# A change to a kernel

A Trainium2 kernel in raw Bass. Each change is traced through the code before it is run; then its result is given, and at the end why.

## The inputs

From the reference program:

~~~python
D_MODEL = 1024
BATCH = 1
SEQ = 256
DEPTH = 2
DEC_BATCH = 8
DEC_SEQ = 4
PAST_LEN = 2048
PAGE_SIZE = 128
D_MIX = D_MODEL
D_A = D_MIX // 4
D_B = D_MIX // 4
D_C = D_MIX // 4
D_D = D_MIX - D_A - D_B - D_C
CONV_A_W = 31
CONV_C_W = 3
CHUNK = 128
N_HEADS_B = 4
HD_B = D_B // N_HEADS_B
POOL_WINDOWS = (2, 4, 8, 16)
N_POOL_GROUPS = 4
POOL_GC = D_D // N_POOL_GROUPS
POOL_PAST = 15
D_IN = 2 * D_A + 2 * D_B + 3 * D_C + D_D
SPLIT_POINTS = (D_A, 2 * D_A, 2 * D_A + D_B, 2 * D_A + 2 * D_B, 2 * D_A + 2 * D_B + D_C,
                2 * D_A + 2 * D_B + 2 * D_C, 2 * D_A + 2 * D_B + 3 * D_C)
D_FF = (7 * D_MODEL) // 2
N_EXPERTS = 8
TOP_K = 2
MOE_BLOCK = 128
N_DENSE = (DEPTH + 1) // 2
N_MOE = DEPTH // 2
ALPHA = (2.0 * DEPTH) ** 0.25
BETA = (8.0 * DEPTH) ** -0.25
LN_EPS = 1e-5
kernel_name = "hymba_conv_gmlp_pool_deepnorm_decode"
~~~

The reference program's inputs, by name, type and shape:

~~~text
x_prompt: float32 [1, 256, 1024]
x_sample: float32 [8, 4, 1024]
state_conv_a: float32 [2, 8, 30, 256]
state_conv_c: float32 [2, 8, 2, 256]
state_pool_d: float32 [2, 8, 15, 256]
ln_in_g: float32 [1024]
ln_in_b: float32 [1024]
w_in: float32 [2, 1024, 2048]
conv_a_w: float32 [2, 31, 256]
conv_a_b: float32 [2, 256]
ln_a_g: float32 [2, 256]
ln_a_b: float32 [2, 256]
ln_v_g: float32 [2, 256]
ln_v_b: float32 [2, 256]
w_s: float32 [2, 4, 128, 128]
b_s: float32 [2, 4, 128]
conv_c_w: float32 [2, 3, 256]
w_pool: float32 [2, 4, 64, 64]
pool_scale: float32 [2, 256]
w_out: float32 [2, 1024, 1024]
ln_mix_g: float32 [2, 1024]
ln_mix_b: float32 [2, 1024]
w_ff_gate: float32 [1, 1024, 3584]
w_ff_up: float32 [1, 1024, 3584]
w_ff_down: float32 [1, 3584, 1024]
w_router: float32 [1, 1024, 8]
w_e_gate: float32 [1, 8, 1024, 3584]
w_e_up: float32 [1, 8, 1024, 3584]
w_e_down: float32 [1, 8, 3584, 1024]
ln_ffn_g: float32 [2, 1024]
ln_ffn_b: float32 [2, 1024]
~~~

## The kernel

This version passes the check below. Parts that the changes do not touch are left out, as marked.

~~~python
from contextlib import ExitStack
import numpy as np
import concourse.bass as bass
from concourse import mybir
ALU = mybir.AluOpType
ACT = mybir.ActivationFunctionType
AX_X = mybir.AxisListType.X
F32 = mybir.dt.float32
F32R = mybir.dt.float32r
I32 = mybir.dt.int32
U32 = mybir.dt.uint32
P = 128
DEPTH, D_MODEL, SEQ, DEC_BATCH, DEC_SEQ = 2, 1024, 256, 8, 4
N_SAMPLE = DEC_BATCH * DEC_SEQ
TOKENS = SEQ + N_SAMPLE
KB = D_MODEL // P
MB = 2
# ... lines 18 to 22 left out
D_FF, N_EXPERTS = 3584, 8
# ... lines 24 to 26 left out
TT = 3
TC = TOKENS + 2
XW = 304
TILE_ROWS = [P, P, TOKENS - 2 * P]
# ... lines 31 to 41 left out
W = 128
# ... lines 43 to 71 left out
    at = 2 * KB + layer * VEC_LAYER
# ... lines 73 to 78 left out
    at = 0
# ... lines 80 to 84 left out
def build(nc, t_in, t_out):
    ctx = ExitStack()
    with ctx:
        def sb(name, shape, dt=F32):
            return ctx.enter_context(nc.sbuf_tensor(name, shape, dt))
        def sem(name):
            return ctx.enter_context(nc.semaphore(name))
# ... lines 92 to 94 left out
        x_hi = sb("x_hi", [P, KB, XW], F32R)
        x_lo = sb("x_lo", [P, KB, XW], F32R)
        ad_hi = sb("ad_hi", [P, 2 * TOKENS], F32R)
        ad_lo = sb("ad_lo", [P, 2 * TOKENS], F32R)
        h_at = (nc.sbuf_base + 31) // 32 * 32
        h = sb("h", [P, KB, TOKENS])
        assert h_at + 2 * 4 * KB * W <= nc.sbuf_base
        r = sb("r", [P, KB, TOKENS])
        ybuf = sb("ybuf", [P, KB * TOKENS])
        ext_at = (nc.sbuf_base + 31) // 32 * 32
# ... lines 105 to 107 left out
        assert ext_at + 2 * 4 * KB * W <= nc.sbuf_base
        work_at = (nc.sbuf_base + 31) // 32 * 32
        work = sb("work", [P, FB * TOKENS])
        assert nc.sbuf_base == work_at + 4 * FB * TOKENS
# ... lines 112 to 114 left out
        odd_at = nc.sbuf_base + (P - nc.sbuf_base) % 512
        ws_t = sb("ws_t", [P, DEPTH, HEADS, CHUNK])
        ws_s = sb("ws_s", [N_SAMPLE, DEPTH, HEADS, N_SAMPLE])
        assert odd_at + 2 * 4 * GB * W <= nc.sbuf_base
        num_at = (nc.sbuf_base + 4 * TT * W + 31) // 32 * 32
        bs = sb("bs", [P, DEPTH, MB, TOKENS])
# ... lines 121 to 128 stand in the diff
        w_router = sb("w_router", [P, KB, N_EXPERTS])
        rstd_at = (nc.sbuf_base + 31) // 32 * 32
        rstd_bc = sb("rstd_bc", [P, TC])
        assert nc.sbuf_base == rstd_at + 4 * TC
        scat = nc.alloc_sbuf_tensor_at("scat0", [P, TOKENS], F32R, offset=rstd_at)
        var_tok = sb("var_tok", [P, TT])
        rstd_tok = sb("rstd_tok", [P, TT])
# ... lines 136 to 138 left out
        x_rows = nc.alloc_sbuf_tensor_at("x_rows", [P, 2, D_MODEL], F32, offset=h_at)
        r_tok = nc.alloc_sbuf_tensor_at("r_tok", [P, TT, D_MODEL], F32, offset=h_at + 2 * 4 * D_MODEL)
        token_rows = nc.dram_tensor("token_rows", [TT * P + TABLED * W, D_MODEL], F32, kind="Internal").ap()
        bank = [ctx.enter_context(nc.psum_tensor(f"bank{i}", [P, 512], F32)) for i in range(8)]
        def part(buf, at, *dims):
            n = int(np.prod(dims))
            v = buf[:, at:at + n]
            if len(dims) == 2:
                v = v.rearrange("p (a b) -> p a b", a=dims[0])
            if len(dims) == 3:
                v = v.rearrange("p (a b c) -> p a b c", a=dims[0], b=dims[1])
            return v, at + n
        at = 0
        acc_a_w, at = part(work, at, MB, TC)
        sig_w, at = part(work, at, MB, TC)
        gv_w, at = part(work, at, MB, TC)
        gu_w, at = part(work, at, MB, TC)
        cc_w, at = part(work, at, MB, TC)
        acc_a, sig, gv, gu, cc = (v[:, :, 0:TOKENS] for v in (acc_a_w, sig_w, gv_w, gu_w, cc_w))
        vn, at = part(work, at, MB, TOKENS)
        sq_s, at = part(work, at, MB, TOKENS)
        acc_c, at = part(work, at, MB, LEN_C)
        sum_a, at = part(work, at, MB, LEN_D)
        sum_b, at = part(work, at, MB, LEN_D)
        v_tok, at = part(work, at, TT, MB * P)
        acc_p, at = part(work, at, MB, SEQ)
        last_prod, at = part(work, at, SEQ)
# ... lines 166 to 183 left out
        r_sum_ffn, _ = part(ybuf, sum_at, TOKENS)
# ... lines 185 to 187 left out
        at = 0
        gate_e, at = part(work, at, 2, GC)
        sel_w, _ = part(bs[:, :, :, :].rearrange("p l b t -> p (l b t)"), 0, TT, W)
        def over_work(name, shape):
            nonlocal at
            t = nc.alloc_sbuf_tensor_at(name, shape, F32R, offset=work_at + 4 * at)
            at += int(np.prod(shape[1:]))
            assert at <= FB * TOKENS
# ... lines 196 to 199 left out
        at = 0
# ... lines 201 to 203 left out
        xs_hi, xs_lo = slots_of(x_hi), slots_of(x_lo)
        y_hi = [nc.alloc_sbuf_tensor_at(f"y_hi{e}", [P, KB, W], F32R, offset=o) for e, o in enumerate((ext_at, h_at))]
        y_lo = [nc.alloc_sbuf_tensor_at(f"y_lo{e}", [P, KB, W], F32R, offset=o + 4 * KB * W)
                for e, o in enumerate((ext_at, h_at))]
        y_rows = [nc.alloc_sbuf_tensor_at(f"y_rows{e}", [P, D_MODEL], F32, offset=ext_at + 4 * D_MODEL * e) for e in range(2)]
        mix_rows = [[x_rows[:, 0, :], x_rows[:, 1, :]], [y_rows[0][:, :], y_rows[1][:, :]], [x_rows[:, 0, :], x_rows[:, 1, :]]]
        tok_rows = [x_rows[:, 0, :], x_rows[:, 1, :], r_tok[:, 2, :]]
        scat = [scat, nc.alloc_sbuf_tensor_at("scat1", [P, TOKENS], F32R, offset=-(-pool_at // 128) * 128)]
        odd_hi = nc.alloc_sbuf_tensor_at("odd_hi", [P, GB * W], F32R, offset=odd_at)
        odd_lo = nc.alloc_sbuf_tensor_at("odd_lo", [P, GB * W], F32R, offset=odd_at + 4 * GB * W)
# ... lines 214 to 229 stand in the diff
        row_stats, at = part(ybuf, at, TT, 12)
        row_mean_var, at = part(ybuf, at, TT, 2)
        less_mean_rstd, at = part(ybuf, at, TT)
        logit_bias, at = part(ybuf, at, TT, N_EXPERTS)
        top_value, at = part(ybuf, at, TT, 8)
        top_index, at = part(ybuf, at, TT, 8)
        top_index = top_index.bitcast(U32)
        top_no, at = part(ybuf, at, TT, 2)
        chosen_wide, at = part(ybuf, at, 4 * N_EXPERTS)
        chosen = chosen_wide[:, 0:TT * N_EXPERTS].rearrange("p (t e) -> p t e", t=TT)
        cand_pos, at = part(ybuf, at, TT, CAND)
        cand_gate, at = part(ybuf, at, TT, CAND)
        col, at = part(ybuf, at, 8, TT)
        row_sum, at = part(ybuf, at, 2 * TT)
        less_mean, at = part(ybuf, at, TT)
        sq_sum, at = part(ybuf, at, TT)
        halves, at = part(ybuf, at, TT, 2)
        carrier, at = part(ybuf, at, 3 * TT)
        counts, at = part(ybuf, at, N_EXPERTS)
        is_extra, at = part(ybuf, at, CAND)
        extra_rank, at = part(ybuf, at, CAND)
        picked, at = part(ybuf, at, MAX_EXTRA, CAND)
        tmp, at = part(ybuf, at, max(MAX_EXTRA, CAND) * CAND)
        tab_f, at = part(ybuf, at, 1 + MAX_EXTRA)
        assert at <= KB * TOKENS
# ... lines 255 to 258 left out
        ident = const("ident")
        before = const("before")
# ... lines 261 to 283 left out
        proj_ready, r_ready, r_summed = sem("proj_ready"), sem("r_ready"), sem("r_summed")
        gate_ready, up_ready, silu_done, act_done = (sem("gate_ready"), sem("up_ready"),
                                                     sem("silu_done"), sem("act_done"))
        down_chunk = sem("down_chunk")
        st_a, st_c, st_d, st_v, st_y = sem("st_a"), sem("st_c"), sem("st_d"), sem("st_v"), sem("st_y")
        router_set, bias_logits = sem("router_set"), sem("bias_logits")
        logits_ready, logits_out, logits_turned = sem("logits_ready"), sem("logits_out"), sem("logits_turned")
        r_turned, tok_stats, mix_var, mix_rstd = sem("r_turned"), sem("tok_stats"), sem("mix_var"), sem("mix_rstd")
        mean_rstd_ready, tok_full, x_full = sem("mean_rstd_ready"), sem("tok_full"), sem("x_full")
        gb_in, rows_scaled, top_diff = sem("gb_in"), sem("rows_scaled"), sem("top_diff")
# ... lines 294 to 300 stand in the diff
        y_rows_free = sem("y_rows_free")
        mix_rows_in = [sem(f"mix_rows_in{t}") for t in range(TT)]
        rows_mixed, y_turned, y_even, y_odd = sem("rows_mixed"), sem("y_turned"), sem("y_even"), sem("y_odd")
        less_mean_done, tok_sq, tok_var = sem("less_mean_done"), sem("tok_sq"), sem("tok_var")
        tok_rstd, tok_normed = sem("tok_rstd"), sem("tok_normed")
        slot_row_ready, x_rows_in = sem("slot_row_ready"), sem("x_rows_in")
        route, tanh_done, chosen_ready, pos_ready = (sem("route"), sem("tanh_done"),
# ... lines 308 to 373 left out
        SCATTER_BANKS = [6, 7, 1, 2, 3, 0]
# ... lines 375 to 381 left out
        D_ORDER = [0, 6, 7, 4, 5, 2, 3, 1]
# ... lines 383 to 388 left out
        def _(sp):
# ... lines 390 to 436 left out
        def _(pe):
            mm = nc.tensor.matmul
# ... lines 439 to 480 left out
            def pair_sums(name, x, sq, pair, pair_sq, use):
                n = LNS.index(name)
                pe.wait_ge(pair, use)
                mm(bank[MEAN_BANK[name]][:, 0:TOKENS], ones[:, :], x, start=True, stop=True).then_inc(ln_mean, 1)
# ... lines 485 to 503 left out
            def first_k(name, outs):
                pe.wait_ge(in_hi_done, in_cuts(name) + 1)
                for out, c, at in outs:
                    for n, w in enumerate((w_hi, w_lo)):
                        mm(out, w[cut_no(c) % SPLIT][:, at:at + P], x_hi[:, 0, 0:TC], start=(n == 0), stop=False,
                           skip_group_check=True)
                pe.wait_ge(in_lo_done, in_cuts(name) + 1)
                for out, c, at in outs:
                    mm(out, w_hi[cut_no(c) % SPLIT][:, at:at + P], x_lo[:, 0, 0:TC], start=False, stop=False,
                       skip_group_check=True)
            def z_first_chunk(c0, i, norm=None):
# ... lines 515 to 519 left out
                for turn, (w, x) in enumerate(order):
# ... lines 521 to 528 left out
                    for k in range(KB):
# ... lines 530 to 535 left out
                        for n in range(FPC * i, FPC * (i + 1)):
                            at = k * FPC * P + Z_BLOCKS[n] % FPC * P
                            last = mm(bank[n][:, 0:TC], w_slots[w][:, at:at + P], x_parts[x][:, k, 0:TC],
                                      start=(turn == 0 and k == 0), stop=(turn == 2 and k == KB - 1),
                                      skip_group_check=True)
# ... lines 541 to 583 left out
            def mixer(layer, c0, norm):
# ... lines 585 to 630 left out
                def project(d, j):
                    c = c1 + j
                    for kk in range(FPC):
                        k = Y_ORDER[j * FPC + kk]
                        at = kk * D_MODEL + d * P
                        last = mm(bank[(6 + d) % 8][:, 0:TOKENS], ring[c % SLOTS][:, at:at + P], y[:, k, :],
                                  start=(j == 0 and kk == 0), stop=(j == KB // FPC - 1 and kk == FPC - 1),
                                  skip_group_check=True)
# ... lines 639 to 652 left out
                if layer:
                    pe.wait_ge(router_set, 4)
# ... lines 655 to 662 left out
                for j in range(3):
                    project(D_ORDER[7], j).then_inc(w_out_done, 1)
# ... lines 665 to 670 left out
                norm = ln_sums(f"mix{layer}", r, sq_l, lambda b: pe.wait_ge(r_ready, 2 * KB * layer + KB))
# ... lines 672 to 727 left out
            norm = ln_sums("ffn0", r, sq_l, lambda b: pe.wait_ge(r_ready, KB + b + 1))
            next(norm)
            c, norm = mixer(1, c, norm)
            def turn_rows(half):
                pe.wait_ge(r_ready, 2 * KB + (5 if half else KB))
                for t in range(TT):
                    rows = TILE_ROWS[t]
                    for j in range(4):
                        last = nc.tensor.transpose(bank[TURN_BANKS[half][t]][0:rows, j * P:(j + 1) * P],
                                                   r[:, 4 * half + j, t * P:t * P + rows], ident)
# ... lines 738 to 760 stand in the diff
            mm(bank[7][:, 0:32], before[:, :], chosen_wide[:, 0:32], start=True, stop=False, skip_group_check=True)
            for t in range(1, TT + 1):
                last = mm(bank[7][:, 8 * t:32], ones[:, :], chosen_wide[:, 0:32 - 8 * t], start=False, stop=(t == TT),
                          skip_group_check=True)
            last.then_inc(pos_ready, 1)
            keep_warm(1, 4)
            def first_bank(k):
                return bank[k // 2][:, k % 2 * 2 * W:(k % 2 + 1) * 2 * W]
            def gather_first():
                pe.wait_ge(pad_ready, 2)
                for half in range(2):
                    for t in range(TT):
# ... lines 773 to 775 left out
                        for k in range(4 * half, 4 * half + 4):
                            mm(first_bank(k), h_tok_hi[:, t, k * P:(k + 1) * P], sel[:, t, :],
                               start=(t == 0 and k % 2 == 0), stop=False, skip_group_check=True)
                    for k in range(4 * half, 4 * half + 4):
                        for t in range(TT):
                            pe.wait_ge(h_tok_lo_done, TT * half + t + 1)
                            last = mm(first_bank(k), h_tok_lo[:, t, k * P:(k + 1) * P], sel[:, t, :], start=False,
                                      stop=(t == TT - 1 and k % 2 == 1), skip_group_check=True)
# ... lines 784 to 810 left out
            def parts(out, hi, lo, w_at, columns, first, last):
                slot = (CUT0 + w_at) % SPLIT
                for n, (x, w) in enumerate(((hi, w_hi), (hi, w_lo), (lo, w_hi))):
                    ins = mm(out, x, w[slot][:, columns], start=(first and n == 0), stop=(last and n == 2),
                             skip_group_check=True)
# ... lines 816 to 825 left out
            def item(i, e, x_from, after, x_next=None, tabled=False):
# ... lines 827 to 895 left out
                for q in range(2):
                    for n, (t, half) in enumerate(SCATTERED):
# ... lines 898 to 900 left out
                        out, to = bank[SCATTER_BANKS[n]][0:rows, :], scat[q][:, t * P:t * P + rows]
                        mm(out, to, y_hi[q][:, 4 * half:4 * half + 4, :], start=(q == 0), stop=False, skip_group_check=True)
                        last = mm(out, to, y_lo[q][:, 4 * half:4 * half + 4, :], start=False, stop=(q == 1),
                                  skip_group_check=True)
# ... lines 905 to 925 left out
        def _(act):
            A = nc.scalar.activation
# ... lines 928 to 930 left out
            def ln_squares(name, x, sq):
                for b in range(LN_BLOCKS[name]):
                    act.wait_ge(ln_xc, LN_AT[name] + b + 1)
                    A(sq[:, b, :], x[:, b, :], ACT.Square).then_inc(ln_sq, 1)
# ... lines 935 to 948 left out
            def cut(c):
# ... lines 950 to 957 left out
                A(w_hi[n % SPLIT][:, :], ring[c % SLOTS][:, :], ACT.Copy).then_inc(hi_done, 1)
            def bias_parts(bias):
                A(x_hi[:, :, TOKENS:TOKENS + 1], vec[:, bias:bias + KB].unsqueeze(2), ACT.Copy).then_inc(bias_hi, 1)
            def scaled_hi(name, x, g, first=0, last=KB):
                for b in range(first, last):
                    act.wait_ge(ln_xc, LN_AT[name] + b + 1)
                    A(x_hi[:, b, 0:TOKENS], x[:, b, :], ACT.Copy, scale=vec[:, g + b:g + b + 1]).then_inc(in_hi_done, 1)
# ... lines 965 to 969 left out
            def mixer(layer, c0):
# ... lines 971 to 993 left out
                def side_prods(n):
                    tap = DVE_TAPS + n
                    for b in range(MB):
                        if n == 0:
                            to = acc_p[:, b, :]
                        else:
                            to = tap_prod[n % 2][b]
                        if n >= 3:
                            act.wait_ge(side_sum, MB * (SIDE_TAPS - 1) * layer + MB * (n - 3) + b + 1)
                        A(to, ext_a[:, b, tap:tap + SEQ], ACT.Copy, scale=v_at("conv_a_w", layer, tap * MB + b)).then_inc(side_prod, 1)
# ... lines 1004 to 1032 left out
                A(v_tok[:, 0:2, :], bank[6][:, :].rearrange("p (t n) -> p t n", t=2), ACT.Copy).then_inc(v_tok_act, 1)
                act.wait_ge(v_turned, 2 * layer + 2)
                A(v_tok[0:N_SAMPLE, 2, :], bank[7][0:N_SAMPLE, 0:MB * P], ACT.Copy).then_inc(v_tok_act, 1)
# ... lines 1036 to 1058 left out
            A(w_hi[0][:, 0:CH // 2], ring[0][:, 0:CH // 2], ACT.Copy).then_inc(half_hi, 1)
# ... lines 1060 to 1069 left out
            def hidden_hi(f):
# ... lines 1071 to 1073 left out
                A(ad_hi[:, f % 2 * TOKENS:(f % 2 + 1) * TOKENS], act_d[:, f, :], ACT.Copy).then_inc(act_hi_done, 1)
# ... lines 1075 to 1077 left out
            for g in range(GROUPS):
                for f in range(FPC * g, FPC * (g + 1)):
                    act.wait_ge(gate_scaled, f + 1)
                    A(gate_d[:, f % 2, :], gate_d[:, f % 2, :], ACT.Silu,
# ... lines 1082 to 1093 left out
                if g == 1:
                    act.wait_ge(up_ready, FB)
                    bias_parts(vec_at("ln_ffn_b", 0))
                if g:
                    cut(DOWN_AT + g + 2)
            scaled_hi("ffn0", r, vec_at("ln_ffn_g", 0))
# ... lines 1100 to 1108 stand in the diff
                rows = TILE_ROWS[t]
                A(tok_rows[t][0:rows, half * 512:(half + 1) * 512], bank[TURN_BANKS[half][t]][0:rows, :], ACT.Identity,
                  scale=rstd_tok[0:rows, t:t + 1], bias=less_mean_rstd[0:rows, t:t + 1]).then_inc(tok_full, 1)
            def row_hi(t, half):
                rows = TILE_ROWS[t]
                A(h_tok_hi[0:rows, t, half * 512:(half + 1) * 512], bank[TURN_BANKS[half][t]][0:rows, :], ACT.Identity,
# ... lines 1115 to 1121 stand in the diff
            for t in range(TT):
                row_hi(t, 1)
            for t in range(TT):
                row_full(t, 1)
            def first_full(q):
                act.wait_ge(gathered, q + 1)
                if q >= 2:
                    act.wait_ge(x_lo_done, q - 1)
                for k in range(2):
                    last = A(gate_e[:, q % 2, k * 2 * W:(k + 1) * 2 * W],
# ... lines 1132 to 1134 left out
            def pair_hi(p, q):
                act.wait_ge(gathered, 4 * p + q + 1)
                A(xs_hi[:, :, 2 * q:2 * q + 2, :], bank[2 + q % 2][:, :].rearrange("p (k e n) -> p e k n", k=2, e=2),
                  ACT.Copy).then_inc(x_hi_done, 1)
            def tokens_full(n, half):
                act.wait_ge(gathered, 4 * PAIRS + 2 * (n - N_EXPERTS) + half + 1)
                for k in range(4):
                    last = A(gate_e[:, half, k * W:(k + 1) * W], bank[4 + half][:, k * W:(k + 1) * W], ACT.Identity,
# ... lines 1143 to 1149 left out
            A(col[:, 2, :], col[:, 2, :], ACT.Tanh, scale=0.5).then_inc(tanh_done, 1)
            for s in (st_a, st_c, st_d):
                act.wait_ge(s, 64 * DEPTH)
            def table_result(i):
                act.wait_ge(chunk_done, i * CPI + SPLIT + CPI)
                act.wait_ge(y_rows_free, i + 1)
                for half in range(2):
                    A(y_rows[i % 2][:, 512 * half:512 * half + 512], bank[4 + half][:, :], ACT.Copy).then_inc(y_out, 1)
            def item(i, e, after, x_next=None, n_items=None, tabled=False, held=False):
                for p in range(CPI + 1):
                    for kind, g in before_split(p):
                        if kind == "silu":
# ... lines 1162 to 1164 left out
                            A(gate_e[:, g % 2, :], bank[2 * (g % 2)][:, :], ACT.Silu).then_inc(e_silu, 1)
                        if kind == "parts":
                            act.wait_ge(a_turned, i * E_GROUPS + g + 1)
                            A(a_hi[g % 2], bank[6][:, :].rearrange("p (f n) -> p f n", f=GB),
                              ACT.Copy).then_inc(a_hi_done, 1)
                    if CUT_AHEAD <= p < CPI:
                        item_arrived(act, i, p)
                        act.wait_ge(chunk_done, i * CPI + p + 1)
                        A(w_hi[(CUT0 + p) % SPLIT][:, :], ring[(START + p) % SLOTS][:, :], ACT.Copy).then_inc(hi_done, 1)
# ... lines 1174 to 1178 left out
                def cut_next():
                    for p in range(CUT_AHEAD):
                        item_arrived(act, i + 1, p)
                        act.wait_ge(chunk_done, i * CPI + CPI + p + 1)
                        A(w_hi[(CUT0 + p) % SPLIT][:, :], ring[(START + p) % SLOTS][:, :], ACT.Copy).then_inc(hi_done, 1)
# ... lines 1184 to 1193 left out
                for half in range(2):
                    A(y_hi[e][:, 4 * half:4 * half + 4, :], bank[4 + half][:, :].rearrange("p (k n) -> p k n", k=4),
                      ACT.Copy, scale=slot_gate[:, e:e + 1]).then_inc(y_hi_done, 1)
# ... lines 1197 to 1219 left out
        def _(dve):
# ... lines 1221 to 1232 left out
            def cut(c):
# ... lines 1234 to 1237 left out
                V.tensor_tensor(w_lo[n % SPLIT][:, :], ring[c % SLOTS][:, :], w_hi[n % SPLIT][:, :].bitcast(F32),
                                ALU.subtract).then_inc(lo_done, 1)
            def bias_parts(bias):
                n = DEFERRED_BIAS.index(bias)
                dve.wait_ge(bias_hi, n + 1)
                V.tensor_tensor(x_lo[:, :, TOKENS:TOKENS + 1], vec[:, bias:bias + KB].unsqueeze(2),
                                x_hi[:, :, TOKENS:TOKENS + 1].bitcast(F32), ALU.subtract).then_inc(bias_lo, 1)
            def scaled_lo(name, x, g, b):
                dve.wait_ge(in_hi_done, in_cuts(name) + b + 1)
                V.scalar_tensor_tensor(out=x_lo[:, b, 0:TOKENS], in0=x[:, b, :], scalar=vec[:, g + b:g + b + 1],
                                       in1=x_hi[:, b, 0:TOKENS].bitcast(F32), op0=ALU.mult,
                                       op1=ALU.subtract).then_inc(in_lo_done, 1)
# ... lines 1250 to 1285 left out
            def residual(use, before, order=range(KB), summed=None):
                dve.wait_ge(h_done, KB * (DEFERRED.index(before) + 1))
                r_sum = None if summed is None else r_sums[use]
                for n, d in enumerate(order):
                    dve.wait_ge(proj_ready, KB * use + n + 1)
                    V.scalar_tensor_tensor(out=r[:, d, :], in0=h[:, d, :], scalar=ALPHA,
                                           in1=bank[(6 + d) % 8][:, 0:TOKENS], op0=ALU.mult,
                                           op1=ALU.add).then_inc(r_ready, 1)
                    last = KB // 2 - 1 if before == "mix0" else KB - 2
                    if summed is not None and 0 < n <= last:
                        dve.wait_ge(r_ready, KB * use + n + 1)
# ... lines 1297 to 1300 left out
            def mixer(layer, c0):
# ... lines 1302 to 1331 left out
                def sample_sums():
                    for b in range(MB):
                        dve.wait_ge(prods, MB * layer + b + 1)
                        V.tensor_reduce(sample_cols(acc_a[:, b, :]), prod_s[layer][b], AX_X, ALU.add).then_inc(summed_s, 1)
                def pooling():
# ... lines 1337 to 1350 left out
                    def less_token(b):
# ... lines 1352 to 1362 left out
                        V.tensor_tensor(dd[:, b, 0:ramp], dd[:, b, 0:ramp], ext_d[:, b, start:start + ramp],
                                        ALU.subtract).then_inc(pooled, 1)
# ... lines 1365 to 1503 left out
            residual(0, "in", D_ORDER, 0)
# ... lines 1505 to 1511 left out
            g, b = vec_at("ln_mix_g", 1), vec_at("ln_mix_b", 1)
            for out, at in ((router_g, g), (router_b, b)):
                V.tensor_tensor(out[:, :, :], w_router[:, :, :],
                                vec[:, at:at + KB].unsqueeze(2).broadcast_to([P, KB, N_EXPERTS]),
                                ALU.mult).then_inc(router_set, 1)
            dve.wait_ge(router_set, 2)
# ... lines 1518 to 1529 stand in the diff
                at = f % 2 * TOKENS
                V.tensor_tensor(ad_lo[:, at:at + TOKENS], act_d[:, f, :], ad_hi[:, at:at + TOKENS].bitcast(F32),
                                ALU.subtract).then_inc(act_lo_done, 1)
            for g in range(GROUPS):
                for f in range(FPC * g, FPC * (g + 1)):
                    dve.wait_ge(gate_ready, f + 1)
                    if f >= 2:
# ... lines 1537 to 1566 left out
            dve.wait_ge(ln_rs, LNS.index("ffn0") + 1)
            cut(DOWN_AT + GROUPS + 2)
            keep_rstd("ffn0")
            mixer(1, DOWN_AT + GROUPS)
            residual(2, "ffn0", D_ORDER)
            dve.wait_ge(bias_logits, 1)
            V.tensor_copy(router_b[:, 0:2, :], bank[7][:, 300:316].rearrange("p (a e) -> p a e", a=2)).then_inc(router_set, 1)
# ... lines 1574 to 1580 stand in the diff
                    dve.wait_ge(r_turned, (0 if half else TT) + t + 1)
                    V.bn_stats(out=row_stats[0:rows, t, 6 * half:6 * half + 6],
                               in_=bank[TURN_BANKS[half][t]][0:rows, :]).then_inc(tok_stats, 1)
            for t in range(TT):
                rows = TILE_ROWS[t]
                dve.wait_ge(tok_stats, 2 + TT + t + 1)
                V.bn_aggr(out=row_mean_var[0:rows, t, :], in_=row_stats[0:rows, t, :]).then_inc(tok_stats, 1)
            dve.wait_ge(tok_stats, 2 + 3 * TT)
            V.tensor_scalar(var_tok[:, :], row_mean_var[:, :, 1], LN_EPS, None, ALU.add).then_inc(mix_var, 1)
            steps = [0]
            def step(ins):
                steps[0] += 1
                ins.then_inc(route, 1)
                dve.wait_ge(route, steps[0])
            def over_experts(v):
                return v.unsqueeze(2).broadcast_to([P, TT, N_EXPERTS])
            rank8 = const("rank8").unsqueeze(1).broadcast_to([P, TT, N_EXPERTS])
            def row_part(n):
                t, half = TURNS[n]
                rows, columns = slice(0, TILE_ROWS[t]), slice(half * 512, (half + 1) * 512)
                return tok_rows[t][rows, columns], (rows, t, columns)
            def tokens_low(*turns):
                for n in turns:
                    full, at = row_part(n)
# ... lines 1605 to 1628 stand in the diff
            for t in range(TT):
                last = V.max_index(out=top_index[:, t, :], in_max=top_value[:, t, :], in_values=logit[:, t, :])
            step(last)
            step(V.tensor_copy(top_no[:, :, :], top_index[:, :, 0:2]))
            step(V.tensor_tensor(hot[:, :, :, :],
                                 const("expert_no", TT).unsqueeze(1).broadcast_to([P, 2, TT, N_EXPERTS]),
                                 top_no.rearrange("p t c -> p c t").unsqueeze(3).broadcast_to([P, 2, TT, N_EXPERTS]),
                                 ALU.is_equal))
            V.tensor_tensor(chosen[:, :, :], hot1, hot2, ALU.add).then_inc(chosen_ready, 1)
            V.tensor_tensor(col[:, 2, :], top_value[:, :, 1], top_value[:, :, 0], ALU.subtract).then_inc(top_diff, 1)
# ... lines 1639 to 1642 left out
            step(V.scalar_tensor_tensor(out=item_p, in0=bank[7][:, 0:24].rearrange("p (t e) -> p t e", t=TT),
                                        scalar=1.0, in1=chosen[:, :, :], op0=ALU.add, op1=ALU.mult))
            step(V.tensor_scalar(item_p, item_p, -1.0, None, ALU.add))
            def select(*columns):
                for e, column in enumerate(columns):
                    for t in range(TT):
                        rows = TILE_ROWS[t]
# ... lines 1650 to 1652 left out
            def select_half(p, e):
                column = 2 * p + e
                for t in range(TT):
                    rows = TILE_ROWS[t]
# ... lines 1657 to 1660 left out
            for t in range(TT):
                V.tensor_tensor(sel[:, t, :].rearrange("p (e n) -> p e n", e=2),
                                const("slot").unsqueeze(1).broadcast_to([P, 2, W]),
                                item_pos[:, t, 0:2].unsqueeze(2).broadcast_to([P, 2, W]), ALU.is_equal).then_inc(sel_ready, 1)
# ... lines 1665 to 1771 left out
            def pair_lo(p, q):
                dve.wait_ge(x_hi_done, 4 * p + q + 1)
                V.tensor_tensor(xs_lo[:, :, 2 * q:2 * q + 2, :],
                                bank[2 + q % 2][:, :].rearrange("p (k e n) -> p e k n", k=2, e=2),
                                xs_hi[:, :, 2 * q:2 * q + 2, :].bitcast(F32), ALU.subtract).then_inc(x_lo_done, 1)
            def tokens_parts(n, half):
# ... lines 1778 to 1781 left out
                V.tensor_tensor(xs_lo[:, 1, 4 * half:4 * half + 4, :], full,
                                xs_hi[:, 1, 4 * half:4 * half + 4, :].bitcast(F32), ALU.subtract).then_inc(x_lo_done, 1)
            for q in range(4):
# ... lines 1785 to 1788 left out
                V.tensor_tensor(xs_lo[:, :, 2 * q:2 * q + 2, :], full, xs_hi[:, :, 2 * q:2 * q + 2, :].bitcast(F32),
                                ALU.subtract).then_inc(x_lo_done, 1)
# ... lines 1791 to 1801 left out
            def item(i, e, after, x_next=None, n_items=None, beside=iter(()), tabled=False):
# ... lines 1803 to 1810 left out
                for p in range(CPI + 1):
                    for kind, g in before_split(p):
                        if kind == "act":
# ... lines 1814 to 1817 left out
                            if g == 0 and not tabled:
                                dve.wait_ge(sel_turned, i + 1)
                                V.tensor_scalar(scat[e][:, :], bank[7][:, 0:TOKENS], 0.0, None, ALU.is_gt)
                                V.tensor_reduce(slot_gate[:, e:e + 1], bank[7][:, 0:TOKENS], AX_X, ALU.max).then_inc(scat_ready, 1)
# ... lines 1822 to 1827 left out
                        if kind == "parts":
                            dve.wait_ge(a_hi_done, i * E_GROUPS + g + 1)
                            V.tensor_tensor(a_lo[g % 2], bank[6][:, :].rearrange("p (f n) -> p f n", f=GB),
                                            a_hi[g % 2].bitcast(F32), ALU.subtract).then_inc(a_lo_done, 1)
                    if CUT_AHEAD <= p < CPI:
                        dve.wait_ge(hi_done, i * CPI + CUT0 + p + 1)
                        V.tensor_tensor(w_lo[(CUT0 + p) % SPLIT][:, :], ring[(START + p) % SLOTS][:, :],
                                        w_hi[(CUT0 + p) % SPLIT][:, :].bitcast(F32), ALU.subtract).then_inc(lo_done, 1)
# ... lines 1836 to 1845 left out
                def cut_next():
                    for p in range(CUT_AHEAD):
                        dve.wait_ge(hi_done, i * CPI + CPI + CUT0 + p + 1)
                        V.tensor_tensor(w_lo[(CUT0 + p) % SPLIT][:, :], ring[(START + p) % SLOTS][:, :],
                                        w_hi[(CUT0 + p) % SPLIT][:, :].bitcast(F32), ALU.subtract).then_inc(lo_done, 1)
# ... lines 1851 to 1857 left out
                for half in range(2):
                    dve.wait_ge(y_hi_done, i * 2 + half + 1)
                    V.scalar_tensor_tensor(out=y_lo[e][:, 4 * half:4 * half + 4, :],
# ... lines 1861 to 1863 left out
                                           op1=ALU.subtract).then_inc(y_lo_done, 1)
# ... lines 1865 to 1886 left out
            V.tensor_copy(row_num[:, :, :], const("row_no").unsqueeze(2).broadcast_to([P, TT, 2])).then_inc(row_num_set, 1)
# ... lines 1888 to 1903 left out
            def norm_rows(t):
                rows = TILE_ROWS[t]
                dve.wait_ge(tok_rstd, t + 1)
                V.tensor_scalar(r_tok[0:rows, t, :], r_tok[0:rows, t, :], less_mean[0:rows, t:t + 1],
                                rstd_tok[0:rows, t:t + 1], ALU.add, ALU.mult).then_inc(tok_normed, 1)
# ... lines 1909 to 1919 left out
        def _(pool):
            G = nc.gpsimd
            def layer_norm_root(name):
                n = LNS.index(name)
                pool.wait_ge(ln_ve, n + 1)
                G.tensor_tensor(rstd_tok[:, :], var_tok[:, :], minus_half[:, :], ALU.pow).then_inc(ln_rs, 1)
            G.memset(w_pool[:, :, :, :], 0.0).then_inc(pool_set, 1)
            pool.wait_ge(pool_set, 1)
            arrived(pool, 0)
            G.tensor_copy(w_hi[0][:, CH // 2:CH], ring[0][:, CH // 2:CH]).then_inc(hi_done, 1)
            def load_past(layer):
                for ext, past, src, done in ((ext_a, PAST_A, "past_a", past_a), (ext_c, PAST_C, "past_c", past_c),
                                             (ext_d, POOL_PAST, "past_d", past_d)):
                    for b in range(MB):
                        v = samples_of(ext, b, past, 0, past)
                        s = t_in[src][layer, b * P:(b + 1) * P]
                        for half in range(2):
                            lo = 4 * half
                            G.dma_start(v[:, lo:lo + 4, :], s[:, lo:lo + 4, :]).then_inc(done, 16)
# ... lines 1939 to 1958 left out
            def store_rows(layer, ext, past, name, done):
                for b in range(MB):
                    G.dma_start(t_out[name + "_p"][layer, b * P:(b + 1) * P], ext[:, b, SEQ:SEQ + past]).then_inc(done, 16)
                    G.dma_start(t_out[name + "_s"][layer, b * P:(b + 1) * P],
                                samples_of(ext, b, past, DEC_SEQ, DEC_SEQ + past)).then_inc(done, 16)
            for layer in range(DEPTH):
# ... lines 1965 to 1972 left out
                for b in range(MB):
                    G.dma_start(t_out["v_p"][layer, b * P:(b + 1) * P], vn[:, b, SEQ - CHUNK:SEQ]).then_inc(st_v, 16)
                    G.dma_start(t_out["v_s"][layer, b * P:(b + 1) * P], vn[:, b, SEQ:TOKENS]).then_inc(st_v, 16)
                for n in range(1, SIDE_TAPS):
                    for b in range(MB):
# ... lines 1978 to 1980 left out
                        G.tensor_tensor(acc_p[:, b, :], acc_p[:, b, :], tap_prod[n % 2][b], ALU.add).then_inc(side_sum, 1)
# ... lines 1982 to 1988 left out
                    for s in (st_a, st_c, st_d):
                        pool.wait_ge(s, 64 * (layer + 1))
                    pool.wait_ge(z_dve, 6 * (layer + 1))
                    load_past(layer + 1)
                if layer + 1 == DEPTH:
                    for s in (st_a, st_c, st_d, st_v):
# ... lines 1995 to 2004 stand in the diff
                    pool.wait_ge(mix_var, 1)
                    G.tensor_tensor(rstd_tok[:, :], var_tok[:, :], minus_half[:, :], ALU.pow).then_inc(mix_rstd, 1)
                    pool.wait_ge(pad_ready, 2)
                    pool.wait_ge(gb_in, 32)
                    pool.wait_ge(pad_ready, 2)
                    G.dma_start(token_rows[TOKENS:TT * P, :], h_tok_hi[TILE_ROWS[2]:P, 2, :].bitcast(F32)).then_inc(rows_out, 16)
                    for t in range(TT):
                        rows = TILE_ROWS[t]
                        pool.wait_ge(rows_staged, t + 1)
                        G.dma_start(token_rows[t * P:t * P + rows, :], r_tok[0:rows, t, :]).then_inc(rows_out, 16)
                    pool.sem_inc(y_rows_free, 2)
                    pool.wait_ge(rows_out, 16 + 16 * TT)
                    def fetch(out, at, done, n=TT * P):
                        G.indirect_dma_start(out=out, out_offset=None, in_=token_rows[0:n, :],
                                             in_offset=bass.IndirectOffsetOnAxis(at, 0)).then_inc(done, 16)
                    for i in range(TABLED):
# ... lines 2021 to 2027 left out
                        G.dma_start(token_rows[at:at + W, :], y_rows[i % 2][:, :]).then_inc(y_rows_out, 16)
# ... lines 2029 to 2081 left out
    rows = np.concatenate([x["x_prompt"].reshape(SEQ, D_MODEL), x["x_sample"].reshape(N_SAMPLE, D_MODEL)])
# ... lines 2083 to 2119 left out
~~~

## The check

Each version is built for the chip and then run in the instruction-level simulator with its race detector on. The run must end, and the outputs must be finite and agree with the reference within bounds. A version can fail by a data race, a semaphore race, a deadlock, NaN or inf, wrong values, a read of memory that it has not written, or a refusal by the build. The simulator fills memory that was never written with NaN and refuses most reads of bytes that still belong to an earlier tile.

## Change 1, to the kernel above

~~~diff
--- before.py
+++ after.py
@@ -121,8 +121,6 @@
         assert num_at + 32 + 8 * TT <= nc.sbuf_base
         row_num = nc.alloc_sbuf_tensor_at("row_num", [P, TT, 2], F32R, offset=num_at)
         token_row = nc.alloc_sbuf_tensor_at("token_row", [P, 2, TT], U32, offset=num_at + 32)
-        assert num_at + 128 + 4 * KB * 2 * N_EXPERTS <= nc.sbuf_base
-        router_parts = nc.alloc_sbuf_tensor_at("router_parts", [P, KB, 2 * N_EXPERTS], F32R, offset=num_at + 128)
         pool_at = (nc.sbuf_base + 31) // 32 * 32
         w_pool = sb("w_pool", [P, DEPTH, MB, P])
         assert pool_at + 128 + 4 * TOKENS <= nc.sbuf_base
@@ -214,16 +212,18 @@
         a_hi = [v[:, 0:GB * W].rearrange("p (f n) -> p f n", f=GB) for v in (ad_hi, odd_hi)]
         a_lo = [v[:, 0:GB * W].rearrange("p (f n) -> p f n", f=GB) for v in (ad_lo, odd_lo)]
         bs_first = bs[:, 0, :, :].rearrange("p b t -> p (b t)")
-        router_g, router_at = part(bs_first, 0, KB, N_EXPERTS)
-        router_b, router_at = part(bs_first, router_at, KB, N_EXPERTS)
+        router_b, router_at = part(bs_first, 0, KB, N_EXPERTS)
         router_sums, router_at = part(bs_first, router_at, 2, N_EXPERTS)
-        two_halves, _ = part(bs_first, router_at, N_EXPERTS)
+        four_groups, router_at = part(bs_first, router_at, N_EXPERTS)
+        router_wide, router_at = part(bs_first, router_at, KB, 32)
+        router_g = router_wide[:, :, 0:N_EXPERTS]
+        assert router_at <= MB * TOKENS
         at = OWN_AT
         slot_gate, at = part(ybuf, at, 2)
         item_pos, at = part(ybuf, at, TT, N_ITEMS)
         item_gate, at = part(ybuf, at, TT, N_ITEMS)
         logit, at = part(ybuf, at, TT, N_EXPERTS)
-        logit_t, at = part(ybuf, at, TOKENS)
+        logit_t, at = part(ybuf, at, TT * P)
         key, at = part(ybuf, at, TT, N_EXPERTS)
         hot, at = part(ybuf, at, 2, TT, N_EXPERTS)
         hot1, hot2 = hot[:, 0, :, :], hot[:, 1, :, :]
@@ -294,7 +294,6 @@
         h_tok_hi_done, h_tok_lo_done = sem("h_tok_hi_done"), sem("h_tok_lo_done")
         pad_ready, r_start = sem("pad_ready"), sem("r_start")
         counts_out = sem("counts_out")
-        r_hi_done, r_lo_done = sem("r_hi_done"), sem("r_lo_done")
         rows_staged, rows_out, row_sums = sem("rows_staged"), sem("rows_out"), sem("row_sums")
         row_num_set = sem("row_num_set")
         y_out, y_rows_out, token_row_ready = sem("y_out"), sem("y_rows_out"), sem("token_row_ready")
@@ -738,23 +737,19 @@
                     last.then_inc(r_turned, 1)
             turn_rows(1)
             turn_rows(0)
-            pe.wait_ge(router_set, 7)
+            pe.wait_ge(router_set, 5)
             for n, k in enumerate(D_ORDER):
-                pe.wait_ge(r_hi_done, n + 1)
-                mm(bank[1][0:2 * N_EXPERTS, 0:TOKENS], router_parts[:, k, :], x_hi[:, k, 0:TOKENS], start=(n == 0), stop=False,
-                   skip_group_check=True)
-            for n, k in enumerate(D_ORDER):
-                pe.wait_ge(r_lo_done, n + 1)
-                last = mm(bank[1][0:N_EXPERTS, 0:TOKENS], router_parts[:, k, 0:N_EXPERTS], x_lo[:, k, 0:TOKENS], start=False,
-                          stop=(n == KB - 1), skip_group_check=True)
+                pe.wait_ge(r_ready, 2 * KB + n + 1)
+                to = 32 * (n % 4)
+                last = mm(bank[1][to:to + 32, 0:TOKENS], router_wide[:, k, :], r[:, k, :], start=(n < 4), stop=(n >= 4),
+                          skip_group_check=True)
             last.then_inc(logits_ready, 1)
-            pe.wait_ge(router_set, 8)
+            pe.wait_ge(router_set, 6)
             keep_warm(7, 3)
             pe.wait_ge(logits_out, 1)
             for t in range(TT):
-                rows = TILE_ROWS[t]
-                last = mm(bank[7][0:rows, 64 + t * 8:64 + t * 8 + 8], logit_t[0:2 * N_EXPERTS, t * P:t * P + rows],
-                          two_halves[0:2 * N_EXPERTS, :], start=True, stop=True)
+                last = mm(bank[7][:, 64 + t * 8:64 + t * 8 + 8], logit_t[:, t * P:(t + 1) * P], four_groups[:, :],
+                          start=True, stop=True)
             last.then_inc(logits_turned, 1)
             keep_warm(1, 8)
             pe.wait_ge(chosen_ready, 1)
@@ -1100,9 +1095,8 @@
             ln_squares("ffn0", r, sq_l)
             cut(DOWN_AT + GROUPS + 2)
             mixer(1, DOWN_AT + GROUPS)
-            for n, d in enumerate(D_ORDER):
-                act.wait_ge(r_ready, 2 * KB + n + 1)
-                A(x_hi[:, d, 0:TOKENS], r[:, d, :], ACT.Copy).then_inc(r_hi_done, 1)
+            act.wait_ge(logits_ready, 1)
+            A(logit_t[:, 0:TOKENS], bank[1][:, 0:TOKENS], ACT.Copy).then_inc(logits_out, 1)
             act.wait_ge(st_v, 128)
             act.wait_ge(mean_rstd_ready, 1)
             def row_full(t, half):
@@ -1115,7 +1109,6 @@
                   scale=rstd_tok[0:rows, t:t + 1], bias=less_mean_rstd[0:rows, t:t + 1]).then_inc(h_tok_hi_done, 1)
             for t in range(TT):
                 if t == 2:
-                    act.wait_ge(logits_ready, 1)
                     act.wait_ge(pad_ready, 2)
                 row_full(t, 0)
                 row_hi(t, 0)
@@ -1518,12 +1511,9 @@
             for n, v in enumerate((router_b, router_g)):
                 V.tensor_reduce(router_sums[:, n, :], v[:, :, :].rearrange("p k e -> p e k"), AX_X,
                                 ALU.add).then_inc(router_set, 1)
-            V.tensor_copy(router_parts[:, :, 0:N_EXPERTS], router_g[:, :, :]).then_inc(router_set, 1)
-            V.tensor_tensor(two_halves[0:2 * N_EXPERTS, :], ident[0:2 * N_EXPERTS, 0:N_EXPERTS],
-                            ident[0:2 * N_EXPERTS, N_EXPERTS:2 * N_EXPERTS], ALU.add).then_inc(router_set, 1)
-            dve.wait_ge(router_set, 6)
-            V.tensor_tensor(router_parts[:, :, N_EXPERTS:2 * N_EXPERTS], router_g[:, :, :],
-                            router_parts[:, :, 0:N_EXPERTS].bitcast(F32), ALU.subtract).then_inc(router_set, 1)
+            V.memset(router_wide[:, :, N_EXPERTS:32], 0.0)
+            V.tensor_reduce(four_groups[:, :], ident.rearrange("p (j e) -> p e j", j=4)[:, 0:N_EXPERTS, :], AX_X,
+                            ALU.add).then_inc(router_set, 1)
             dve.wait_ge(st_v, 64)
             def hidden_lo(f):
                 dve.wait_ge(act_hi_done, f + 1)
@@ -1574,7 +1564,7 @@
             dve.wait_ge(r_turned, 1)
             V.memset(row_mean_var[:, :, :], 1.0).then_inc(tok_stats, 1)
             V.memset(chosen_wide[:, :], 0.0)
-            V.memset(logit[:, :, :], 0.0).then_inc(tok_stats, 1)
+            V.memset(logit_t[:, TOKENS:TT * P], 0.0).then_inc(tok_stats, 1)
             for half in (1, 0):
                 for t in range(TT):
                     rows = TILE_ROWS[t]
@@ -1605,24 +1595,19 @@
                     dve.wait_ge(tok_full, n + 1)
                     dve.wait_ge(h_tok_hi_done, n + 1)
                     V.tensor_tensor(h_tok_lo[at], full, h_tok_hi[at].bitcast(F32), ALU.subtract).then_inc(h_tok_lo_done, 1)
-            dve.wait_ge(logits_ready, 1)
-            V.tensor_copy(logit_t[0:2 * N_EXPERTS, :], bank[1][0:2 * N_EXPERTS, 0:TOKENS]).then_inc(logits_out, 1)
+            def to_experts(v):
+                return v.unsqueeze(1).broadcast_to([P, TT, N_EXPERTS])
+            dve.wait_ge(router_set, 6)
+            step(V.tensor_tensor(logit_bias[:, :, :], over_experts(row_mean_var[:, :, 0]), to_experts(router_b[:, 1, :]),
+                                 ALU.mult))
+            dve.wait_ge(logits_turned, 1)
+            step(V.tensor_tensor(logit[:, :, :], bank[7][:, 64:64 + TT * N_EXPERTS].rearrange("p (t e) -> p t e", t=TT),
+                                 logit_bias[:, :, :], ALU.subtract))
             dve.wait_ge(mix_rstd, 1)
             V.scalar_tensor_tensor(out=less_mean_rstd[:, :], in0=row_mean_var[:, :, 0], scalar=-1.0, in1=rstd_tok[:, :],
                                    op0=ALU.mult, op1=ALU.mult).then_inc(mean_rstd_ready, 1)
-            dve.wait_ge(mean_rstd_ready, 1)
-            dve.wait_ge(router_set, 8)
-            for t in range(TT):
-                last = V.scalar_tensor_tensor(out=logit_bias[:, t, :], in0=router_b[:, 1, :], scalar=less_mean_rstd[:, t:t + 1],
-                                              in1=router_b[:, 0, :], op0=ALU.mult, op1=ALU.add)
-            step(last)
-            dve.wait_ge(logits_turned, 1)
-            for t in range(TT):
-                rows, at = TILE_ROWS[t], 64 + t * N_EXPERTS
-                last = V.scalar_tensor_tensor(out=logit[0:rows, t, :], in0=bank[7][0:rows, at:at + N_EXPERTS],
-                                              scalar=rstd_tok[0:rows, t:t + 1], in1=logit_bias[0:rows, t, :],
-                                              op0=ALU.mult, op1=ALU.add)
-            step(last)
+            step(V.tensor_tensor(logit[:, :, :], logit[:, :, :], over_experts(rstd_tok[:, :]), ALU.mult))
+            step(V.tensor_tensor(logit[:, :, :], logit[:, :, :], to_experts(router_b[:, 0, :]), ALU.add))
             for t in range(TT):
                 last = V.max(out=top_value[:, t, :], in_=logit[:, t, :])
             step(last)
@@ -1995,10 +1980,6 @@
                         pool.wait_ge(s, 64 * DEPTH)
                     for n in range(2):
                         G.dma_start(y_rows[n][:, :], t_in["mix_gb"][n]).then_inc(gb_in, 16)
-                    for n, d in enumerate(D_ORDER):
-                        pool.wait_ge(r_hi_done, n + 1)
-                        G.tensor_tensor(x_lo[:, d, 0:TOKENS], r[:, d, :], x_hi[:, d, 0:TOKENS].bitcast(F32),
-                                        ALU.subtract).then_inc(r_lo_done, 1)
                     pool.wait_ge(r_turned, 1)
                     for v in (h_tok_hi, h_tok_lo):
                         G.memset(v[:, 2, :].bitcast(F32), 0.0).then_inc(pad_ready, 1)
~~~

### Trace

**1. The hunks.**
- Constants: `router_parts` (F32R, at `num_at + 128`) is removed.
- Views: over `bs_first` come `router_b`, `router_sums`, `four_groups` and `router_wide` [P,8,32], with `router_g` as its first 8 columns. In `ybuf`, `logit_t` grows from 288 to 384 columns.
- Semaphores: `r_hi_done` and `r_lo_done` are removed.
- PE: eight F32 matmuls go into four partition groups of bank 1. The turn into bank 7 uses all of `logit_t`, 128 columns per tile. `router_set` waits become 5 and 6.
- ACT: the copies of `r` to `x_hi` go. The copy of bank 1 to `logit_t` moves here and increments `logits_out`. The wait on `logits_ready` at t == 2 goes.
- DVE setup: a memset of `router_wide[:, :, 8:32]`, and a reduction of `ident` into `four_groups`.
- DVE statistics: the memset of `logit` becomes a memset of `logit_t[:, 288:384]`.
- DVE logits: four whole-tile instructions replace the per-tile ones.
- Pool: the `x_lo` subtraction goes, with its waits.

**2. Do the views fit in `bs_first`?** 64 + 16 + 8 + 256 = 344 columns, against MB * TOKENS = 576. The new assert holds. The region is layer 0's `bs`, and the writes follow `residual(0, ...)`, when that layer's gating is over. This closes. The `ybuf` total grows by 96 columns; `OWN_AT`, `CAND` and `N_ITEMS` are not printed, so that total cannot be formed.

**3. `router_set`.** The two products give 2, the two sums 4, `four_groups` 5, and the copy from bank 7 makes 6. PE's mixer waits for 4, before the router matmuls it waits for 5, and before `keep_warm(7, 3)` for 6. Does anything publish the memset of `router_wide[:, :, 8:32]`, which has no increment? The next DVE instruction is the `four_groups` reduction, which increments. The Trainium skill's page on the Vector engine says that the next op does not start until the pipe empties, and DVE is strict FIFO. Count 5 therefore covers the memset. All 32 columns of each `router_wide[:, k, :]` are written.

**4. Router matmuls.** With n = 0..3, `to` = 0, 32, 64, 96 and `start` is true. With n = 4..7 the same four outputs accumulate and `stop` is true. Can one start clear another group's bits? The Trainium skill's PSUM page gives the zero region as bank times the quadrants written, so the four groups are independent. Each output is 32 partitions by 288 fp32 columns, 1152 bytes, inside one bank. The start partitions are legal column tiles, K = 128, and both operands are F32.

Does bank 1 still hold a projection? (6 + 3) % 8 = 1, so DVE reads it at n = 6 of `residual(2, ...)`. PE has by then passed `turn_rows(0)`, which waits for `r_ready` 2 * KB + 8 = 24. All eight reads have completed, and the new waits 17..24 already hold.

**5. The group sum.** `ident` viewed as four groups of 32, sliced to 8 and reduced over j, gives 1 where p % 32 = e. The turn then sums the four partial logits of each expert. Rows 8..31 of each group are zero products, so no stale partition enters. Values agree.

**6. Who writes `logit_t` before PE reads it?** Columns 0:288 come from ACT: `A(logit_t[:, 0:TOKENS], bank[1][:, 0:TOKENS], ACT.Copy).then_inc(logits_out, 1)`. Columns 288:384 come from DVE: `V.memset(logit_t[:, TOKENS:TT * P], 0.0).then_inc(tok_stats, 1)`. PE at t = 0 reads 0:128, at t = 1 128:256, at t = 2 256:384. The last trip reads 96 columns that DVE wrote.

Which wait of PE covers the memset? Its waits from `turn_rows` on are:
- `r_ready` up to 24, set by `residual(2, ...)`, before the memset in DVE's stream;
- `router_set` 5, set far earlier;
- `router_set` 6, set by the copy out of bank 7, which stands before `dve.wait_ge(r_turned, 1)` and so before the memset;
- `logits_out` 1, from ACT.

Could the order arrive through ACT? Before its copy, ACT waits for `logits_ready`, which is PE's own increment; before that it is in `mixer(1, ...)`, whose work precedes `residual(2, ...)`. The memset itself waits for `r_turned` 1, which PE raises in `turn_rows(1)`. It can only run beside or after PE's following instructions. Its increment goes to `tok_stats`, whose printed waits are all DVE's own. The bodies of `keep_warm` and of ACT's mixer are left out; nothing printed puts a wait on `tok_stats` there.

So the DVE write of `logit_t[:, 288:384]` and the PE read at t = 2 are unordered. In the old code the padding memset was of `logit`, written and read on DVE only, and PE's tile 2 read just 32 columns. In practice the memset has a long head start, so values would probably be right, but that is timing and no semaphore states it.

**7. DVE logits.** `logit_bias` = mean × sum of g. The raw logits less that, times rstd, plus the sum of b, is the old formula. RAW pairs: `tok_stats` 11 covers `row_mean_var`, `router_set` 6 covers `router_b`, `logits_turned` covers bank 7, `mix_rstd` covers `rstd_tok`, and `step` covers the rest. One input is PSUM, the other SBUF, which is legal. Padding rows have mean and variance 1, hence finite results.

**8. Deadlock?** ACT waits for `logits_ready`, then copies. PE waits for `logits_out`, then raises `logits_turned`. DVE waits for that, then raises `mean_rstd_ready`, which ACT awaits only after its copy. No cycle.

**9. Removed waits.** ACT's t == 2 wait is covered by the earlier `logits_ready`. Pool loses `r_hi_done`, but still waits for `r_turned` before clearing the `h_tok` pads. That follows PE's projections of layer 1, and the `st_*` waits remain. `keep_warm(1, 8)` writes bank 1 after `logits_out`, so after ACT's read. These hold.

**10. Weighing.** The arithmetic, counts, banks and PSUM groups hold. One new cross-engine access has no edge: the memset of `logit_t`'s tail on DVE against PE's third turn. A detector that works from ordering should report it on any schedule. The unseen `ybuf` total is the lesser risk. The forecast is a data race on `logit_t`.

Verdict before the run: it fails with a data race (chance of passing: 14 in 100).

### Result

The version failed with a data race.

~~~text
RaceCondition: Single-core race (core 0)
READ(ybuf) without proper synchronization with prior op WRITE(ybuf) which is DVE instruction #563, but this READ is only synchronized with DVE instructions through #560.
Prior Instruction I-12808 : DVE Memset out=[dt.float32@ybuf_set+904:[[2304, 128], [1, 96]]] mode=Const constant=0  update:S[tok_stats]++1
Current Instruction I-4056 :  PE Matmult out=[dt.float32@bank7_set+80:[[512, 128], [1, 8]]] in=[dt.float32@bs_set+80:[[1152, 128], [1, 8]], dt.float32@ybuf_set+872:[[2304, 128], [1, 128]]] start_tensor_calc=True stop_tensor_calc=True tile_size=(128, 128) tile_position=(0, 0)  update:S[logits_turned]++1
~~~

## Trying a fix

Step 6 found this fault. DVE #563 is its memset of `logit_t[:, TOKENS:TT * P]`, 96 columns at `ybuf_set+904`; PE's read of 128 columns from +872 is turn t = 2. PE must wait for `tok_stats` 2, that memset's own increment.

~~~diff
--- before.py
+++ after.py
@@ -748,4 +748,5 @@
             keep_warm(7, 3)
             pe.wait_ge(logits_out, 1)
+            pe.wait_ge(tok_stats, 2)
             for t in range(TT):
                 last = mm(bank[7][:, 64 + t * 8:64 + t * 8 + 8], logit_t[:, t * P:(t + 1) * P], four_groups[:, :],
~~~

The first two `tok_stats` increments come from the memsets of `row_mean_var` and the tail, so count 2 orders the write before the turn. Later increments follow both on DVE. The memset needs only `r_turned` 1, which PE raises in `turn_rows(1)`, so no cycle arises. No space changes. The remaining risk is a later fault hidden by this one, in the whole-tile logits or in left-out users of the reused buffers; it looks modest. Chance of passing: 82 in 100.

The patched version passed the check.

The run confirms that `pe.wait_ge(tok_stats, 2)` orders the tail's memset before the third turn and that no other fault shows in the check; the patched version was not run on a chip. It cures the fault. Standing before the loop, it also holds turns 0 and 1, which do not read the tail, so their freedom from the memset is given up. The memset of `router_wide[:, :, N_EXPERTS:32]` still has no increment of its own: PE counts only that of the next DVE instruction.

## Why change 1 failed

The rule, that a read of memory that another engine wrote must be synchronized with that write, is in the message and in the Trainium skill's overview, which calls unsynced concurrent access to the same memory a real hazard. A chip lacks the ordering too; whether the memset ever loses was not run. Before the change, the tile 2 turn read 32 columns and the padding memset was of `logit`, which the printed lines use on DVE alone.

The trace in hindsight. The forecast was right, and step 6 decided it.

One of step 3's two reasons is bad: "Count 5 therefore covers the memset" does not follow from "the next op does not start until the pipe empties"; it follows from the other, that DVE is strict FIFO, since the increment on the later DVE instruction fires at its completion. The Vector page that step 3 cites calls that drain a start-to-start gap, not a data-visibility fence, and says that an op that is not held starts earlier. The patched version keeps this memset of `router_wide` without an increment, and the check accepts it; for a chip that settles nothing.

The failing run settles step 6's doubt about the left-out bodies of `keep_warm` and ACT's mixer: they do not order this pair. The `ybuf` total of step 2 did not stop the build.

To carry over. When a change widens an operand so that a second engine supplies its padding, list the writer of each column range and check that the reader is ordered after every writer, by a wait of its own or through a chain of other waits, and not only after the engine that fills the main part.
